# A change to a kernel

A Trainium2 kernel in raw Bass for eight cores. Each change is traced through the code before it is run; then its result is given, and at the end why.

## The inputs

From the reference program:

~~~python
D_MODEL = 1024
BATCH = 4
SEQ = 4096
DEPTH = 2
N_MIXERS = 2
MLSTM_HEADS = 4
MLSTM_DQK = D_MODEL // (2 * MLSTM_HEADS)
MLSTM_DV = D_MODEL // MLSTM_HEADS
MLSTM_QK = MLSTM_HEADS * MLSTM_DQK
MLSTM_V = MLSTM_HEADS * MLSTM_DV
MLSTM_IN = 2 * MLSTM_QK + 2 * MLSTM_V + 2 * MLSTM_HEADS
CHUNK = 64
SCONV_WIDTH = D_MODEL
CONV_K = 3
D_FF = 2816
EPS = 1e-6
def setup_inputs(seed: int = 0) -> dict:
    key = jax.random.key(seed)
    ks = jax.random.split(key, 24)
    f32 = jnp.float32
    def nrm(k, shape, scale):
        return jax.random.normal(k, shape, f32) * scale
    def gain(k, shape):
        return 1.0 + 0.02 * jax.random.normal(k, shape, f32)
    b_i = 0.1 * jax.random.normal(ks[3], (MLSTM_HEADS,), f32)
    b_f = 3.0 + 0.5 * jax.random.normal(ks[4], (MLSTM_HEADS,), f32)
    return {
        "x": jax.random.normal(ks[0], (BATCH, SEQ, D_MODEL), f32),
        "l0_norm_mix": gain(ks[1], (D_MODEL,)),
        "l0_mlstm_w_in": nrm(ks[2], (D_MODEL, MLSTM_IN), D_MODEL ** -0.5),
        "l0_mlstm_b_gates": jnp.concatenate([b_i, b_f]),
        "l0_mlstm_head_norm": gain(ks[5], (MLSTM_HEADS, MLSTM_DV)),
        "l0_mlstm_w_out": nrm(ks[6], (MLSTM_V, D_MODEL), MLSTM_V ** -0.5),
        "l0_norm_ffn": gain(ks[7], (D_MODEL,)),
        "l0_ffn_w_up": nrm(ks[8], (D_MODEL, 2 * D_FF), D_MODEL ** -0.5),
        "l0_ffn_conv_w": nrm(ks[9], (CONV_K, 2 * D_FF), CONV_K ** -0.5),
        "l0_ffn_conv_b": nrm(ks[10], (2 * D_FF,), 0.02),
        "l0_ffn_w_down": nrm(ks[11], (D_FF, D_MODEL), D_FF ** -0.5),
        "l1_norm_mix": gain(ks[12], (D_MODEL,)),
        "l1_sconv_w_in": nrm(ks[13], (D_MODEL, 3 * SCONV_WIDTH), D_MODEL ** -0.5),
        "l1_sconv_conv_w": nrm(ks[14], (CONV_K, SCONV_WIDTH), CONV_K ** -0.5),
        "l1_sconv_conv_b": nrm(ks[15], (SCONV_WIDTH,), 0.02),
        "l1_sconv_w_out": nrm(ks[16], (SCONV_WIDTH, D_MODEL), SCONV_WIDTH ** -0.5),
        "l1_norm_ffn": gain(ks[17], (D_MODEL,)),
        "l1_ffn_w_up": nrm(ks[18], (D_MODEL, 2 * D_FF), D_MODEL ** -0.5),
        "l1_ffn_conv_w": nrm(ks[19], (CONV_K, 2 * D_FF), CONV_K ** -0.5),
        "l1_ffn_conv_b": nrm(ks[20], (2 * D_FF,), 0.02),
        "l1_ffn_w_down": nrm(ks[21], (D_FF, D_MODEL), D_FF ** -0.5),
        "final_norm": gain(ks[22], (D_MODEL,)),
    }
~~~

## The kernel

This version passes the check below. Parts that the changes do not touch are left out, as marked.

~~~python
import math
import numpy as np
from contextlib import ExitStack
import concourse.bass as bass
import concourse.mybir as mybir
from concourse.bass_utils import run_bass_kernel_spmd
F32 = mybir.dt.float32
BF16 = mybir.dt.bfloat16
AF = mybir.ActivationFunctionType
ALU = mybir.AluOpType
NCORES = 8
D = 1024
KC = 8
NTOK = 2048
HALO = 8
XW = HALO + NTOK
NPC = 16
NPRE = NPC * 128
PAD = 120
DFF = 2816
NFB = 22
EPS = 1e-6
SLOT = 18432
FFN_GROUPS = [(0, 5), (5, 10), (10, 16), (16, 22)]
SC_GROUPS = [(0, 4), (4, 8)]
TILES = [(4, 415), (415, 826), (826, 1237), (1237, 1648), (1648, 2056)]
XB = 413
V_G = 0
V_FC = 40
V_SC = V_FC + 352
V_HN = V_SC + 32
V_BG = V_HN + 8
V_FLAG = V_BG + 8
# ... lines 34 to 152 stand in the diff
                except Exception:
                    pass
                if ins.is_dma:
                    inst.then_inc(ins.sem, 16)
                elif ins.signals:
                    inst.then_inc(engsem[e], 1)
            if e == "sp":
# ... lines 160 to 166 stand in the diff
            @block.scalar
            def _(h):
                run("act", h)
            @block.vector
            def _(h):
                run("dve", h)
            @block.gpsimd
            def _(h):
                run("pool", h)
            @block.sync
# ... lines 177 to 184 stand in the diff
    xm = dt_in("xm", [D, XW])
    xp = dt_in("xp", [NPRE, D])
    vec_d = dt_in("vec", [128, NV])
# ... lines 188 to 197 left out
    with ExitStack() as st:
        P = Prog(nc, st)
        sb = lambda n, s, d: st.enter_context(nc.sbuf_tensor(n, s, d))
        X = sb("X", [128, KC, XW], F32)
        RA = sb("RA", [128, 2 * SLOT], BF16)
        CX = sb("CX", [128, 5 * KC * XB], BF16)
        NSC = 8960
        SC = sb("SC", [128, NSC], F32)
        vec = sb("vecs", [128, NV], F32)
        cf = sb("cfs", [128, 384], F32)
        cb = sb("cbs", [128, 256], BF16)
        ones_bf = sb("ones_bf", [128, 128], BF16)
        invd_bf = sb("invd_bf", [128, 128], BF16)
        banks = [st.enter_context(nc.psum_tensor("B%d" % i, [128, 512], F32)) for i in range(8)]
        bankbf = [b[:].bitcast(BF16) for b in banks]
        tri = cf[:, 0:128]
        trir = cf[:, 128:256]
# ... lines 215 to 225 stand in the diff
            if bias is not None:
# ... lines 227 to 246 stand in the diff
            def __init__(self, lo, hi):
# ... lines 248 to 260 left out
        def k3(ap, k):
            return ap.rearrange("p (k n) -> p k n", k=k)
# ... lines 263 to 270 left out
        slot = [RA[:, 0:SLOT], RA[:, SLOT:2 * SLOT]]
        Wq = k3(slot[0][:, 0:16448], KC)
        Wo = k3(slot[1][:, 0:8192], KC)
        Wout = k3(slot[1][:, 8192:16384], KC)
        w0v = kview(w0_in)
        xmv = kview(xm)
        UW = [384, 256]
        xn = [k3(CX[:, 0:3072], KC), k3(CX[:, 3304:3304 + 2048], KC)]
        og = [k3(CX[:, 6608:6608 + 3072], KC), k3(CX[:, 9680:9680 + 2048], KC)]
        hs0 = k3(CX[:, 11728:11728 + 3072], KC)
        bm = Bump(0, NSC)
        hs1 = k3(bm.b(2048), KC)
        hs = [hs0, hs1]
        qT = [k3(bm.b(4 * UW[i]), 4) for i in range(2)]
        kT = [k3(bm.b(4 * UW[i]), 4) for i in range(2)]
# ... lines 286 to 288 left out
        hst = [slot[1][:, 16384:17408], slot[1][:, 17408:18432]]
        C_f = bm.f(1024)
        C_bf = CX[:, 14800:14800 + 1024]
        sqs = [bm.b(264) for _ in range(4)] + [CX[:, 5352 + 264 * i:5352 + 264 * (i + 1)] for i in range(4)]
        rstd = bm.f(264)
# ... lines 294 to 296 left out
        n_bf = bm.b(4)
# ... lines 298 to 300 left out
        scl = bm.f(4)
# ... lines 302 to 309 left out
        xT = [k3(xTb[:, 1024 * i:1024 * (i + 1)], KC) for i in range(2)]
        ZT = [X[:, 6 + i // 4, XH + 256 * (i % 4):XH + 256 * (i % 4 + 1)].bitcast(BF16) for i in range(8)]
        pre_keys = ["xs%d" % i for i in range(NXS)] + ["xT0", "xT1"] + ["ZT%d" % i for i in range(8)]
# ... lines 313 to 319 stand in the diff
        units = [dict(c0=0, n=264, off=PAD, lcs=[0, 128, 256])]
        for k in range(7):
            units.append(dict(c0=264 + 256 * k, n=256, off=0, lcs=[0, 128]))
# ... lines 323 to 325 left out
        def load_x(U):
            c0, n = units[U]["c0"], units[U]["n"]
            wk = xkeys(c0, c0 + n)
            if c0 >= XH:
                wk = wk + pre_keys
# ... lines 331 to 333 left out
        DMA("pool", cb[:], cb_d, [], ["cb"], "cb")
        DMA("pool", Wq[:, :, 2048:2056], w0v[:, :, 3072:3080], [], ["w_g"], "w_g")
        DMA("pool", Wq[:, :, 512:1024], w0v[:, :, 512:1024], [], ["w_k"], "w_k")
# ... lines 337 to 345 stand in the diff
            b, s, i = j % NXS, psm[j % 4], NPC - 1 - j
            ACT(xt[i], xs[b], AF.Square, ["xs%d" % b], ["xt%d" % i, "pss%d" % (j % 4)], scale=1.0 / 32.0, accum_out=s["ss"][:, 0:1])
            ACT(s["rs"][:, 0:1], s["ss"][:, 0:1], AF.Ln, ["pss%d" % (j % 4)], ["prs%d" % (j % 4)], bias=EPS)
# ... lines 349 to 393 left out
        def tick(k=1):
            while k > 0 and bgq:
                bgq.pop(0)()
                k -= 1
# ... lines 398 to 409 stand in the diff
                bk = fbank()
                for kc in range(KC):
                    MM(banks[bk][:, 0:n], invd_bf[:], sqs[kc][:, 0:n], kc == 0, kc == KC - 1, ["sq%d" % kc, "invd"], ["B%d" % bk])
                ACT(rstd[:, 0:n], banks[bk][:, 0:n], AF.Ln, ["B%d" % bk], ["rstd"], bias=EPS)
                ACT(rstd[:, 0:n], rstd[:, 0:n], AF.Exp, ["rstd"], ["rstd"], scale=-0.5)
            def ap(kc):
# ... lines 416 to 422 stand in the diff
        nfb = [3]
# ... lines 424 to 432 left out
        def proj_mm(bk, W, base, blist, n, src, wkeys, skeys):
# ... lines 434 to 440 stand in the diff
                bl, n, off = blocks(U)
                b = bl[gi]
# ... lines 443 to 453 stand in the diff
            def f():
                P.lbl = "OG(%d,%d)" % (U, gi)
                bl, n, off = blocks(U)
                b = bl[gi]
                pr = U % 2
                bk = fbank()
# ... lines 460 to 471 stand in the diff
            def f():
                P.lbl = "WO(%d,%d)" % (U, gi)
                bl, n, off = blocks(U)
                b = bl[gi]
# ... lines 476 to 484 stand in the diff
        CFK = ["Cf%d" % h for h in range(4)]
        def G(c):
            P.lbl = "G(%d)" % c
            U, lc = chunks[c]
# ... lines 489 to 495 stand in the diff
            if c == 0:
                TS(sm["l4"], sm["l4"], vec[:, V_PM:V_PM + 1], ALU.mult, ["l4%d" % cp, "vec"], ["l4%d" % cp])
# ... lines 498 to 509 left out
        def V(c, half):
            P.lbl = "V(%d,%d)" % (c, half)
            U, lc = chunks[c]
            pr, cp = U % 2, c % 2
# ... lines 514 to 520 stand in the diff
        def KT(c):
            P.lbl = "KT(%d)" % c
# ... lines 523 to 529 stand in the diff
            U, lc = chunks[c]
# ... lines 531 to 537 stand in the diff
            U, lc = chunks[c]
            pr, cp = U % 2, c % 2
            for h in range(4):
                bk = 4 + h // 2
# ... lines 542 to 552 stand in the diff
            sm = small[cp]
            TT(dab, banks[7][:, 272:276], sm["E"][:, 4:8], ALU.mult, ["B7", "E%d" % cp], ["dab"])
# ... lines 555 to 558 left out
            for h in range(4):
                bk = 4 + h // 2
                ACT(junk, banks[bk][:, (h % 2) * 256:(h % 2) * 256 + 256], AF.Square, ["B%d" % bk, "d2"], ["junk", "ssr%d" % cp],
                    scale=d2[:, h:h + 1], accum_out=sm["ssr"][:, h:h + 1])
# ... lines 563 to 569 left out
        def HST(c):
            P.lbl = "HST(%d)" % c
            cp = c % 2
# ... lines 573 to 579 stand in the diff
            E = small[cp]["E"]
# ... lines 581 to 604 left out
        def HT(c):
            P.lbl = "HT(%d)" % c
# ... lines 607 to 614 stand in the diff
# ... lines 615 to 622 left out
        P.lbl = "pre_n"
# ... lines 624 to 636 left out
        P.lbl = "pre_C"
# ... lines 638 to 645 left out
        for U in range(2, NU):
# ... lines 647 to 658 left out
        for U in range(1, NU):
# ... lines 660 to 676 left out
        XN = [k3(CX[:, k * KC * XB:(k + 1) * KC * XB], KC) for k in range(5)]
        nx = dict(sq=None, rstd=None)
        def norm_tile(k, gcol, xnkeys, final=False):
            a, b = TILES[k]
            if final:
                a = max(a, HALO)
            elif k == 0:
# ... lines 684 to 690 stand in the diff
            def step(kc):
                def f():
# ... lines 693 to 699 stand in the diff
                        MM(banks[bk][:, 0:n], invd_bf[:], sq2[m % NSQ][:, 0:n], m == 0, m == KC - 1, ["nsq%d" % (m % NSQ), "invd"], ["B%d" % bk])
                return f
# ... lines 702 to 723 stand in the diff
            elif k > 0:
# ... lines 725 to 731 left out
        TW = 414
        ag = [bf.f(TW), bf.f(TW)]
# ... lines 734 to 745 stand in the diff
        phases = [("ffn", 0, FFN_GROUPS), ("sconv", 1, SC_GROUPS), ("ffn", 1, FFN_GROUPS)]
# ... lines 747 to 753 stand in the diff
            b0, b1 = grp[gi]
            nb = b1 - b0
            s = slot[i % 2]
            P.lbl = "load_w(%d)" % i
            sk = SKEYS[i] if i < 2 else ["wu%d" % (i - 2), "wd%d" % (i - 2)]
            npart = 2 if kind == "ffn" else 3
            src = kview(w_up[layer]) if kind == "ffn" else kview(w1_in)
            stride = DFF if kind == "ffn" else D
            aps = []
            for part in range(npart):
                ap = k3(s[:, part * KC * nb * 128:(part + 1) * KC * nb * 128], KC)
                DMA("pool", ap, src[:, :, part * stride + b0 * 128:part * stride + b1 * 128], [], sk + ["wu%d" % i], "slot%du" % (i % 2))
                aps.append(ap)
            d_ap = k3(s[:, npart * KC * nb * 128:npart * KC * nb * 128 + nb * 1024], nb)
            dsrc = w_dn[layer] if kind == "ffn" else w1_out
            DMA("pool", d_ap, dsrc[b0 * 128:b1 * 128, :].rearrange("(j p) n -> p j n", p=128), [], ["wd%d" % i], "slot%dd" % (i % 2))
            W[i] = dict(parts=aps, down=d_ap, nb=nb, b0=b0)
        for c in range(NCH):
            U, lc = chunks[c]
            nxt = c + 1 if c + 1 < NCH else None
            fl = list(fill.get(c, []))
# ... lines 775 to 782 left out
            if last_in_U and U + 2 < NU:
# ... lines 784 to 790 stand in the diff
# ... lines 791 to 801 left out
            if nxt is not None:
                V(nxt, 0)
# ... lines 804 to 810 stand in the diff
            tick()
            if nxt is not None:
# ... lines 813 to 820 left out
# ... lines 821 to 827 stand in the diff
# ... lines 828 to 835 left out
        def start_norm(k, gcol, final=False, keys=()):
            pre, fin, post = norm_tile(k, gcol, list(keys), final)
            def fin2():
                fin()
                postq.extend(post)
            def lastf():
                pre[-1]()
                dnq.append(fin2)
            preq.extend(pre[:-1] + [lastf])
        upc = [0]
        dnc = [0]
        def up(i, k):
# ... lines 848 to 850 left out
            o0, o1 = TILES[k]
# ... lines 852 to 858 stand in the diff
            dl = down_list(i, k)
            for j in range(w["nb"]):
                par = upc[0] % 2
                upc[0] += 1
                bks = {}
                for q in order:
# ... lines 865 to 867 left out
# ... lines 868 to 874 stand in the diff
                        base = V_FC + layer * 176
                        dst = (ag[par], av[par])[q]
                        nm = ("ag%d" if q == 0 else "av%d") % par
# ... lines 878 to 883 left out
                        if q == 1:
                            ACT(sg[par][:, 0:no], ag[par][:, 0:no], AF.Silu, ["ag%d" % par], ["sg%d" % par])
# ... lines 886 to 892 stand in the diff
                        wc = [vec[:, V_SC + blk * 3 + t:V_SC + blk * 3 + t + 1] for t in range(3)]
                        bc = vec[:, V_SC + 24 + blk:V_SC + 24 + blk + 1]
                        cx, ck, yy, yk = ag[par], "ag%d" % par, av[par], "av%d" % par
                        TT(cx[:, 0:n], cx[:, 0:n], banks[bk][:, 0:n], ALU.mult, [ck, "B%d" % bk], [ck])
                        ACT(yy[:, 0:no], cx[:, 2:n], AF.Identity, [ck, "vec"], [yk], scale=wc[2], bias=bc)
# ... lines 898 to 904 stand in the diff
# ... lines 905 to 909 left out
        def down_list(i, k):
            pi, gi = seqg[i]
            kind, layer, grp = phases[pi]
# ... lines 913 to 919 stand in the diff
                def f(dc=dc):
# ... lines 921 to 923 left out
# ... lines 924 to 931 stand in the diff
        nx["bank"] = 7
        nx["sq"] = nx["sq"] + [bf.b(416) for _ in range(2)]
# ... lines 934 to 940 stand in the diff
# ... lines 941 to 982 left out
        P.emit(final_waits=["yout"])
# ... lines 984 to 990 left out
    cb = np.concatenate([np.eye(128, dtype=np.float32), tri], axis=1)
# ... lines 992 to 996 left out
    for i, nm in enumerate(["l0_norm_mix", "l0_norm_ffn", "l1_norm_mix", "l1_norm_ffn", "final_norm"]):
# ... lines 998 to 1017 left out
    cf, cb = make_consts()
    wnames = ["l0_w_in", "l0_w_out", "l0_w_up", "l0_w_down", "l1_w_in", "l1_w_out", "l1_w_up", "l1_w_down"]
    src = {"l0_w_in": "l0_mlstm_w_in", "l0_w_out": "l0_mlstm_w_out", "l0_w_up": "l0_ffn_w_up", "l0_w_down": "l0_ffn_w_down",
           "l1_w_in": "l1_sconv_w_in", "l1_w_out": "l1_sconv_w_out", "l1_w_up": "l1_ffn_w_up", "l1_w_down": "l1_ffn_w_down"}
# ... lines 1022 to 1041 left out
~~~

## The check

Each version is built for the chip and then run in the instruction-level simulator with its race detector on. The run must end, and the outputs must be finite and agree with the reference within bounds. A version can fail by a data race, a semaphore race, a deadlock, NaN or inf, wrong values, a read of memory that it has not written, or a refusal by the build. The simulator fills memory that was never written with NaN and refuses most reads of bytes that still belong to an earlier tile. The race detector takes semaphore waits and drains, with what follows from them, as order. Queue order serves between TensorE's matmuls and transposes, except in the row-tile case below; on another engine it does not order a compute instruction's write after an earlier compute instruction's read, whatever the distance. It also counts as data races, when nothing orders them, two engines on one PSUM bank and 32-partition quadrant, reads included; two matmuls from different row tiles of one tiling mode into one bank and quadrant; and two Pool instructions in which different Q7 cores both read or both write the same 16 partitions, the cores being counted from each operand's start partition. A wait on an engine's compute instruction covers its earlier compute instructions. Most reads of SBUF or PSUM bytes last written under another tensor's name are refused, padding included.

## Change 1, to the kernel above

~~~diff
--- before.py
+++ after.py
@@ -34,119 +34,196 @@
 V_PM = V_FLAG + 1
 NV = V_PM + 1
 class Instr:
-    __slots__ = ("eng", "fn", "deps", "signals", "sigval", "is_dma", "sem", "semval", "idx", "semkey", "lbl")
+    __slots__ = ("eng", "fn", "deps", "is_dma", "sem", "semval", "semkey", "lbl", "cost", "prio", "glue", "table", "nbytes",
+                 "left", "users", "ready", "end", "pos", "rank", "signals", "sigval", "waits", "known", "seq")
 class Prog:
     ENGS = ("pe", "act", "dve", "pool", "sp")
+    HOP = 0.2
+    STICK = 60
     def __init__(self, nc, stack):
         self.nc = nc
         self.stack = stack
-        self.lists = {e: [] for e in self.ENGS}
+        self.all = []
         self.last_w = {}
         self.readers = {}
         self.dma_sems = {}
+        self.last_dma = {}
         self.engsem = {}
-        self.fence = []
-        self.fenced = {e: True for e in self.ENGS}
         self.lbl = ""
         self.names = {}
         self.alias = {}
+        self.boost = 0
     def _sem(self, name):
         return self.stack.enter_context(self.nc.semaphore(name))
-    def set_fence(self):
-        self.fence = []
-        for e in self.ENGS:
-            if self.lists[e]:
-                self.fence.append(self.lists[e][-1])
-            self.fenced[e] = False
-    def add(self, eng, fn, reads=(), writes=(), dma_sem=None):
+    def add(self, eng, fn, reads=(), writes=(), dma_sem=None, cost=0.2, glue=False, table=None, nbytes=0):
         ins = Instr()
-        ins.eng = eng
-        ins.fn = fn
-        ins.signals = False
-        ins.sigval = 0
-        ins.is_dma = dma_sem is not None
-        ins.idx = len(self.lists[eng])
-        ins.sem = None
-        ins.semval = 0
-        ins.semkey = dma_sem
-        ins.lbl = self.lbl
+        ins.eng, ins.fn, ins.is_dma, ins.semkey = eng, fn, dma_sem is not None, dma_sem
+        ins.sem, ins.semval, ins.lbl, ins.cost, ins.table, ins.nbytes = None, 0, self.lbl, cost, table, nbytes
+        ins.prio, ins.glue = len(self.all) - self.boost, None
         extra = []
         for k in writes:
             extra += self.alias.pop(k, [])
         if extra:
             writes = list(writes) + extra
-        deps = []
-        seen = set()
-        def dep(d, force=False):
-            if d is None or id(d) in seen:
-                return
-            seen.add(id(d))
-            if (not force) and (not d.is_dma) and d.eng == eng and not ins.is_dma:
-                if eng == "pe":
-                    return
-                if ins.idx - d.idx > 3:
-                    return
-            if d.is_dma and ins.is_dma and d.semkey == ins.semkey:
-                return
-            deps.append(d)
-            if not d.is_dma:
-                d.signals = True
+        deps = {}
         for k in reads:
-            dep(self.last_w.get(k))
+            d = self.last_w.get(k)
+            if d is not None:
+                deps[id(d)] = d
         for k in writes:
-            dep(self.last_w.get(k))
-            rd = self.readers.get(k)
-            if rd:
-                for r in rd.values():
-                    dep(r)
-        if not self.fenced[eng] and eng in ("pe", "act", "dve"):
-            self.fenced[eng] = True
-            for f in self.fence:
-                if f.eng != eng or f.is_dma:
-                    dep(f, force=True)
-        ins.deps = deps
+            d = self.last_w.get(k)
+            if d is not None:
+                deps[id(d)] = d
+            for d in self.readers.get(k, ()):
+                deps[id(d)] = d
+        order = None
         if ins.is_dma:
             if dma_sem not in self.dma_sems:
                 self.dma_sems[dma_sem] = [self._sem("d_" + str(dma_sem)), 0]
             ent = self.dma_sems[dma_sem]
             ent[1] += 16
-            ins.sem = ent[0]
-            ins.semval = ent[1]
+            ins.sem, ins.semval = ent[0], ent[1]
+            order = self.last_dma.get(dma_sem)
+            if order is not None:
+                deps[id(order)] = order
+            self.last_dma[dma_sem] = ins
+        ins.deps = list(deps.values())
         for k in reads:
-            rd = self.readers.setdefault(k, {})
-            rd[("dma", id(ins)) if ins.is_dma else eng] = ins
+            self.readers.setdefault(k, []).append(ins)
         for k in writes:
             self.last_w[k] = ins
-            self.readers[k] = {}
-        self.lists[eng].append(ins)
+            self.readers[k] = []
+        if glue:
+            self.all[-1].glue = ins
+        self.all.append(ins)
         return ins
+    def order(self):
+        glued = set(id(i.glue) for i in self.all if i.glue is not None)
+        for i in self.all:
+            i.left, i.users, i.ready, i.end, i.pos = len(i.deps), [], 0.0, None, -1
+        for i in self.all:
+            for d in i.deps:
+                d.users.append(i)
+        wait = {e: [] for e in self.ENGS}
+        cand = {e: [] for e in self.ENGS}
+        free = {e: 0.0 for e in self.ENGS}
+        soon = {e: math.inf for e in self.ENGS}
+        table = None
+        bus = 0.0
+        n = 0
+        def offer(i):
+            if id(i) not in glued:
+                wait[i.eng].append(i)
+                soon[i.eng] = min(soon[i.eng], i.ready)
+        for k, i in enumerate(self.all):
+            i.seq = k
+        for i in self.all:
+            if i.left == 0:
+                offer(i)
+        lists = {e: [] for e in self.ENGS}
+        total = len(self.all)
+        while n < total:
+            best = None
+            for e in self.ENGS:
+                if cand[e]:
+                    s = free[e]
+                elif wait[e]:
+                    s = max(free[e], soon[e])
+                else:
+                    continue
+                if best is None or s < best[0]:
+                    best = (s, e)
+            s, e = best
+            if soon[e] <= s + 1e-9:
+                cand[e] += [x for x in wait[e] if x.ready <= s + 1e-9]
+                wait[e] = [x for x in wait[e] if x.ready > s + 1e-9]
+                soon[e] = min([x.ready for x in wait[e]], default=math.inf)
+            c = cand[e]
+            i = min(c, key=lambda x: (x.prio, x.seq))
+            if e == "act" and i.table not in (None, table):
+                same = [x for x in c if x.table in (None, table) and x.prio < i.prio + self.STICK]
+                if same:
+                    i = min(same, key=lambda x: (x.prio, x.seq))
+            c.remove(i)
+            while i is not None:
+                t = max(free[e], i.ready)
+                if e == "act" and i.table is not None and i.table != table:
+                    t += 1.3 if table is not None else 0.0
+                    table = i.table
+                free[e] = t + i.cost
+                if i.is_dma:
+                    bus = max(bus, t + i.cost + 1.0) + i.nbytes / 1.0e6 / (0.21 if e == "sp" else 0.15)
+                    i.end = bus + 1.0
+                else:
+                    i.end = t + i.cost
+                i.pos = len(lists[e])
+                i.rank = n
+                lists[e].append(i)
+                n += 1
+                for u in i.users:
+                    u.left -= 1
+                    hop = self.HOP if (u.eng != e or i.is_dma) else (0.0 if e == "pe" else 0.1)
+                    at = i.end + hop
+                    if i.is_dma and u.is_dma and u.semkey == i.semkey:
+                        at = t + i.cost
+                    u.ready = max(u.ready, at)
+                    if u.left == 0:
+                        offer(u)
+                i = i.glue
+                if i is not None:
+                    assert i.left == 0 and i.eng == e
+        self.lists = lists
+        self.span = max(i.end for i in self.all)
+    def sync(self):
+        know = {e: {} for e in self.ENGS}
+        for i in self.all:
+            i.signals = False
+        for i in sorted(self.all, key=lambda x: x.rank):
+            k = know[i.eng]
+            need = {}
+            for d in i.deps:
+                if d.is_dma:
+                    if i.is_dma and d.semkey == i.semkey:
+                        continue
+                    key, v = ("d", d.semkey), d.semval
+                else:
+                    if d.eng == i.eng and not i.is_dma:
+                        if i.eng == "pe" or i.pos - d.pos > 3:
+                            continue
+                    key, v = ("e", d.eng), d.pos + 1
+                if key not in need or need[key][0] < v:
+                    need[key] = (v, d)
+            i.waits = []
+            for key, (v, d) in sorted(need.items(), key=lambda x: -x[1][1].rank):
+                if k.get(key, 0) >= v:
+                    continue
+                i.waits.append(d)
+                if not d.is_dma:
+                    d.signals = True
+                for kk, vv in d.known.items():
+                    if k.get(kk, 0) < vv:
+                        k[kk] = vv
+                k[key] = v
+            i.known = dict(k)
     def emit(self, final_waits=()):
-        nc = self.nc
+        self.order()
+        self.sync()
         for e in self.ENGS:
             self.engsem[e] = self._sem("e_" + e)
             cnt = 0
             for ins in self.lists[e]:
-                if ins.signals and not ins.is_dma:
+                if ins.signals:
                     cnt += 1
                     ins.sigval = cnt
         engsem = self.engsem
         lists = self.lists
         def run(e, handle):
-            waited = {}
             for ins in lists[e]:
-                needs = {}
-                for d in ins.deps:
+                for d in ins.waits:
                     if d.is_dma:
-                        s, v = d.sem, d.semval
+                        handle.wait_ge(d.sem, d.semval)
                     else:
-                        s, v = engsem[d.eng], d.sigval
-                    key = id(s)
-                    if key not in needs or needs[key][1] < v:
-                        needs[key] = (s, v)
-                for key, (s, v) in needs.items():
-                    if waited.get(key, 0) < v:
-                        handle.wait_ge(s, v)
-                        waited[key] = v
+                        handle.wait_ge(engsem[d.eng], d.sigval)
                 inst = ins.fn(handle)
                 try:
                     self.names[str(inst.ins.name)] = ins.lbl
@@ -160,7 +237,7 @@
                 for k in final_waits:
                     ent = self.dma_sems[k]
                     handle.wait_ge(ent[0], ent[1])
-        with nc.Block() as block:
+        with self.nc.Block() as block:
             @block.tensor
             def _(h):
                 run("pe", h)
@@ -177,8 +254,8 @@
             def _(h):
                 run("sp", h)
 CUTS = sorted(set([0, 2, XW] + [264 + 256 * i for i in range(8)] + [a for a, _ in TILES]))
-def xkeys(c0, c1):
-    return ["X%d" % a for a, b in zip(CUTS[:-1], CUTS[1:]) if a < c1 and b > c0]
+def xkeys(c0, c1, kcs=range(KC)):
+    return ["X%d_%d" % (a, kc) for a, b in zip(CUTS[:-1], CUTS[1:]) if a < c1 and b > c0 for kc in kcs]
 def build_program():
     nc = bass.Bass("TRN2", target_bir_lowering=False)
     dt_in = lambda n, s: nc.dram_tensor(n, s, F32, kind="ExternalInput").ap()
@@ -215,11 +292,14 @@
         ones_f = cf[:, 256:384]
         ident = cb[:, 0:128]
         maskc = cb[:, 128:256]
-        def MM(out, lhsT, rhs, start, stop, reads, writes):
-            P.add("pe", lambda e: e.matmul(out, lhsT=lhsT, rhs=rhs, start=start, stop=stop), reads, writes)
+        def free(ap):
+            return math.prod(ap.shape[1:])
+        def MM(out, lhsT, rhs, start, stop, reads, writes, cost=None):
+            P.add("pe", lambda e: e.matmul(out, lhsT=lhsT, rhs=rhs, start=start, stop=stop), reads, writes,
+                  cost=cost or max(0.026, free(out) / 2400.0))
         def TR(out, in_, reads, writes):
-            P.add("pe", lambda e: e.transpose(out, in_, ident), list(reads) + ["cb"], writes)
-        def ACT(out, in_, func, reads, writes, scale=None, bias=None, accum_out=None):
+            P.add("pe", lambda e: e.transpose(out, in_, ident), list(reads) + ["cb"], writes, cost=0.056)
+        def ACT(out, in_, func, reads, writes, scale=None, bias=None, accum_out=None, glue=False):
             kw = {}
             if scale is not None:
                 kw["scale"] = scale
@@ -227,20 +307,26 @@
                 kw["bias"] = bias
             if accum_out is not None:
                 kw["accum_out"] = accum_out
-            P.add("act", lambda e: e.activation(out=out, in_=in_, func=func, **kw), reads, writes)
+            table = {AF.Exp: "e", AF.Ln: "e", AF.Silu: "s"}.get(func)
+            cost = 0.2 + 0.0008 * free(out) + (0.2 if accum_out is not None else 0.0) + (0.16 if func == AF.Identity else 0.0)
+            P.add("act", lambda e: e.activation(out=out, in_=in_, func=func, **kw), reads, writes, cost=cost, table=table, glue=glue)
         def TT(out, in0, in1, op, reads, writes, eng="dve"):
-            P.add(eng, lambda e: e.tensor_tensor(out=out, in0=in0, in1=in1, op=op), reads, writes)
+            cost = 0.15 + 0.0011 * free(out) if eng == "dve" else 0.1 + 0.0021 * free(out)
+            P.add(eng, lambda e: e.tensor_tensor(out=out, in0=in0, in1=in1, op=op), reads, writes, cost=cost)
         def TS(out, in0, s1, op0, reads, writes, s2=None, op1=None):
+            cost = 0.16 + 0.0007 * free(out)
             if op1 is None:
-                P.add("dve", lambda e: e.tensor_scalar(out=out, in0=in0, scalar1=s1, scalar2=None, op0=op0), reads, writes)
+                P.add("dve", lambda e: e.tensor_scalar(out=out, in0=in0, scalar1=s1, scalar2=None, op0=op0), reads, writes, cost=cost)
             else:
-                P.add("dve", lambda e: e.tensor_scalar(out=out, in0=in0, scalar1=s1, scalar2=s2, op0=op0, op1=op1), reads, writes)
+                P.add("dve", lambda e: e.tensor_scalar(out=out, in0=in0, scalar1=s1, scalar2=s2, op0=op0, op1=op1), reads, writes, cost=cost)
         def STT(out, in0, scalar, in1, op0, op1, reads, writes):
-            P.add("dve", lambda e: e.scalar_tensor_tensor(out=out, in0=in0, scalar=scalar, in1=in1, op0=op0, op1=op1), reads, writes)
+            P.add("dve", lambda e: e.scalar_tensor_tensor(out=out, in0=in0, scalar=scalar, in1=in1, op0=op0, op1=op1), reads, writes,
+                  cost=0.16 + 0.0012 * free(out))
         def CP(out, in_, reads, writes):
-            P.add("dve", lambda e: e.tensor_copy(out=out, in_=in_), reads, writes)
+            P.add("dve", lambda e: e.tensor_copy(out=out, in_=in_), reads, writes, cost=0.15 + 0.0011 * free(out))
         def DMA(eng, out, in_, reads, writes, sem):
-            P.add(eng, lambda e: e.dma_start(out=out, in_=in_), reads, writes, dma_sem=sem)
+            P.add(eng, lambda e: e.dma_start(out=out, in_=in_), reads, writes, dma_sem=sem, cost=0.1 if eng == "sp" else 0.9,
+                  nbytes=128 * free(out) * (4 if eng == "sp" else 2))
         def MEMSET(eng, ap, v, writes):
             P.add(eng, lambda e: e.memset(ap, v), [], writes)
         class Bump:
@@ -313,7 +399,8 @@
         kw_keys = ["pkw%d" % i for i in range(NPC)]
         xt_keys = ["xt%d" % i for i in range(NPC)]
         for U in range(2):
-            P.alias["og%d" % U] = list(kw_keys)
+            for vb in range(8):
+                P.alias["og%d_%d" % (U, vb)] = list(kw_keys)
         P.alias["hs0"] = list(kw_keys)
         def load_xs(i, b):
             DMA("sp", xs[b], xp[128 * i:128 * (i + 1), :], [], ["xs%d" % b], "xs%d" % b)
@@ -337,9 +424,9 @@
         for j in range(2, NXS):
             load_xs(NPC - 1 - j, j % NXS)
         MEMSET("dve", lacc, 0.0, ["lacc"])
-        MEMSET("pool", xn[0][:, :, 0:PAD], 0.0, ["xn0"])
-        MEMSET("pool", qT[0][:, :, 0:PAD], 0.0, ["qT0"])
-        MEMSET("pool", kT[0][:, :, 0:PAD], 0.0, ["kT0"])
+        MEMSET("pool", xn[0][:, :, 0:PAD], 0.0, ["xn0_%d" % kc for kc in range(KC)])
+        MEMSET("pool", qT[0][:, :, 0:PAD], 0.0, ["qT0_%d" % h for h in range(4)])
+        MEMSET("pool", kT[0][:, :, 0:PAD], 0.0, ["kT0_%d" % h for h in range(4)])
         LNS = math.log(128.0 ** 0.5)
         def pre_load(j):
             P.lbl = "pre_load(%d)" % j
@@ -398,12 +485,11 @@
         def norm_unit(U):
             g = units[U]
             c0, n, off, pr = g["c0"], g["n"], g["off"], U % 2
-            rk = xkeys(c0, c0 + n)
             def sq(kc):
                 def f():
                     P.lbl = "normU_sq(%d)" % U
                     xin = X[:, kc, c0:c0 + n]
-                    TT(sqs[kc][:, 0:n], xin, xin, ALU.mult, rk, ["sq%d" % kc], eng="pool")
+                    TT(sqs[kc][:, 0:n], xin, xin, ALU.mult, xkeys(c0, c0 + n, [kc]), ["sq%d" % kc], eng="pool")
                 return f
             def mm():
                 P.lbl = "normU_mm(%d)" % U
@@ -416,7 +502,7 @@
                 def f():
                     P.lbl = "normU_ap(%d)" % U
                     STT(xn[pr][:, kc, off:off + n], X[:, kc, c0:c0 + n], vec[:, V_G + kc:V_G + kc + 1], rstd[:, 0:n],
-                        ALU.mult, ALU.mult, rk + ["rstd", "vec"], ["xn%d" % pr])
+                        ALU.mult, ALU.mult, xkeys(c0, c0 + n, [kc]) + ["rstd", "vec"], ["xn%d_%d" % (pr, kc)])
                 return f
             return [sq(kc) for kc in range(KC)] + [mm], [ap(kc) for kc in range(KC)]
         fcnt = [0]
@@ -434,7 +520,7 @@
             for x_, blk in enumerate(blist):
                 for kc in range(KC):
                     MM(banks[bk][:, x_ * n:(x_ + 1) * n], W[:, kc, base + blk * 128:base + (blk + 1) * 128], src(kc),
-                       kc == 0, kc == KC - 1, wkeys + skeys, ["B%d" % bk])
+                       kc == 0, kc == KC - 1, wkeys + [skeys % kc], ["B%d" % bk])
         def QK(U, gi):
             def f():
                 P.lbl = "QK(%d,%d)" % (U, gi)
@@ -443,11 +529,11 @@
                 pr = U % 2
                 bk = fbank()
                 isk = b[0] >= 4
-                proj_mm(bk, Wq, 0, b, n, lambda kc: xn[pr][:, kc, off:off + n], ["w_k" if isk else "w_q"], ["xn%d" % pr])
+                proj_mm(bk, Wq, 0, b, n, lambda kc: xn[pr][:, kc, off:off + n], ["w_k" if isk else "w_q"], "xn%d_%%d" % pr)
                 t = kT if isk else qT
                 h0 = b[0] % 4
                 dst = t[pr][:, h0:h0 + len(b), off:off + n]
-                ACT(dst, k3(banks[bk][:, 0:len(b) * n], len(b)), AF.Copy, ["B%d" % bk], [("kT%d" if isk else "qT%d") % pr])
+                ACT(dst, k3(banks[bk][:, 0:len(b) * n], len(b)), AF.Copy, ["B%d" % bk], [("kT%d_%d" if isk else "qT%d_%d") % (pr, h0 + x_) for x_ in range(len(b))])
                 tick()
             return f
         def OG(U, gi):
@@ -460,12 +546,12 @@
                 w = len(b) * n
                 t = ogt[gi % 2][:, 0:w]
                 tk = "ogt%d" % (gi % 2)
-                proj_mm(bk, Wo, 0, b, n, lambda kc: xn[pr][:, kc, off:off + n], ["slot1a"], ["xn%d" % pr])
+                proj_mm(bk, Wo, 0, b, n, lambda kc: xn[pr][:, kc, off:off + n], ["slot1a"], "xn%d_%%d" % pr)
                 ACT(t, banks[bk][:, 0:w], AF.Exp, ["B%d" % bk], [tk], scale=-1.0)
                 ACT(t, t, AF.Ln, [tk], [tk], bias=1.0)
                 ACT(t, t, AF.Exp, [tk], [tk], scale=-1.0)
                 for x_, vb in enumerate(b):
-                    TS(og[pr][:, vb, off:off + n], t[:, x_ * n:(x_ + 1) * n], vec[:, V_HN + vb:V_HN + vb + 1], ALU.mult, [tk, "vec"], ["og%d" % pr])
+                    TS(og[pr][:, vb, off:off + n], t[:, x_ * n:(x_ + 1) * n], vec[:, V_HN + vb:V_HN + vb + 1], ALU.mult, [tk, "vec"], ["og%d_%d" % (pr, vb)])
                 tick()
             return f
         def WO(U, gi):
@@ -476,9 +562,9 @@
                 pr = U % 2
                 c0 = units[U]["c0"]
                 bk = fbank()
-                proj_mm(bk, Wout, 0, b, n, lambda kc: hs[pr][:, kc, off:off + n], ["slot1b"], ["hs%d" % pr])
+                proj_mm(bk, Wout, 0, b, n, lambda kc: hs[pr][:, kc, off:off + n], ["slot1b"], "hs%d" % pr + "%.0s")
                 dst = X[:, b[0]:b[0] + len(b), c0:c0 + n]
-                xk = xkeys(c0, c0 + n)
+                xk = xkeys(c0, c0 + n, b)
                 TT(dst, dst, k3(banks[bk][:, 0:len(b) * n], len(b)), ALU.add, ["B%d" % bk] + xk, xk)
                 tick()
             return f
@@ -489,7 +575,7 @@
             pr, cp = U % 2, c % 2
             sm = small[cp]
             for kc in range(KC):
-                MM(banks[7][:, 256:264], xn[pr][:, kc, lc:lc + 128], Wq[:, kc, 2048:2056], kc == 0, kc == KC - 1, ["xn%d" % pr, "w_g"], ["B7"])
+                MM(banks[7][:, 256:264], xn[pr][:, kc, lc:lc + 128], Wq[:, kc, 2048:2056], kc == 0, kc == KC - 1, ["xn%d_%d" % (pr, kc), "w_g"], ["B7"])
             TT(sm["gl"], banks[7][:, 256:264], vec[:, V_BG:V_BG + 8], ALU.add, ["B7", "vec"], ["gl%d" % cp])
             ACT(sm["e4"], sm["gl"][:, 4:8], AF.Exp, ["gl%d" % cp], ["e4%d" % cp], scale=-1.0)
             ACT(sm["l4"], sm["e4"], AF.Ln, ["e4%d" % cp], ["l4%d" % cp], bias=1.0)
@@ -514,7 +600,7 @@
             bk = fbank()
             for kc in range(KC):
                 MM(banks[bk][:], xn[pr][:, kc, lc:lc + 128], Wq[:, kc, 1024 + 512 * half:1536 + 512 * half], kc == 0, kc == KC - 1,
-                   ["xn%d" % pr, "w_v"], ["B%d" % bk])
+                   ["xn%d_%d" % (pr, kc), "w_v"], ["B%d" % bk])
             TT(k3(Vs[cp][:, 512 * half:512 * half + 512], 2), k3(banks[bk][:], 2), bcl(small[cp]["E"][:, 2 * half:2 * half + 2], 2, 256),
                ALU.mult, ["B%d" % bk, "E%d" % cp], ["v%d_%d" % (cp, half)])
             tick()
@@ -523,7 +609,7 @@
             U, lc = chunks[c]
             pr, cp = U % 2, c % 2
             for h in range(4):
-                TR(bankbf[7][:, h * 128:(h + 1) * 128], kT[pr][:, h, lc:lc + 128], ["kT%d" % pr], ["B7"])
+                TR(bankbf[7][:, h * 128:(h + 1) * 128], kT[pr][:, h, lc:lc + 128], ["kT%d_%d" % (pr, h)], ["B7"])
             TT(k3(kwt[cp], 4), k3(bankbf[7][:, 0:512], 4), bcl(small[cp]["E"][:, 8:12], 4, 128), ALU.mult, ["B7", "E%d" % cp], ["kw%d" % cp])
         def S(c):
             P.lbl = "S(%d)" % c
@@ -531,7 +617,7 @@
             pr, cp = U % 2, c % 2
             for h in range(4):
                 MM(banks[3][:, h * 128:(h + 1) * 128], kT[pr][:, h, lc:lc + 128], qT[pr][:, h, lc:lc + 128], True, True,
-                   ["kT%d" % pr, "qT%d" % pr], ["B3"])
+                   ["kT%d_%d" % (pr, h), "qT%d_%d" % (pr, h)], ["B3"])
             TT(k3(SmT[cp], 4), k3(banks[3][:], 4), bcm(maskc, 4, 128), ALU.mult, ["B3", "cb"], ["SmT%d" % cp])
         def NUM(c):
             P.lbl = "NUM(%d)" % c
@@ -542,11 +628,11 @@
                 o = banks[bk][:, (h % 2) * 256:(h % 2) * 256 + 256]
                 MM(o, SmT[cp][:, h * 128:(h + 1) * 128], Vs[cp][:, h * 256:(h + 1) * 256], True, False,
                    ["SmT%d" % cp, "v%d_%d" % (cp, h // 2)], ["B%d" % bk])
-                MM(o, qT[pr][:, h, lc:lc + 128], C_bf[:, h * 256:(h + 1) * 256], False, True, ["qT%d" % pr, "Cbf"], ["B%d" % bk])
+                MM(o, qT[pr][:, h, lc:lc + 128], C_bf[:, h * 256:(h + 1) * 256], False, True, ["qT%d_%d" % (pr, h), "Cbf"], ["B%d" % bk])
             for h in range(4):
                 o = banks[7][:, 272 + h:273 + h]
                 MM(o, SmT[cp][:, h * 128:(h + 1) * 128], small[cp]["eb"][:, h:h + 1], True, False, ["SmT%d" % cp, "eb%d" % cp], ["B7"])
-                MM(o, qT[pr][:, h, lc:lc + 128], n_bf[:, h:h + 1], False, True, ["qT%d" % pr, "nbf"], ["B7"])
+                MM(o, qT[pr][:, h, lc:lc + 128], n_bf[:, h:h + 1], False, True, ["qT%d_%d" % (pr, h), "nbf"], ["B7"])
         def SSQ(c):
             P.lbl = "SSQ(%d)" % c
             cp = c % 2
@@ -573,7 +659,7 @@
             for h in range(4):
                 bk = 4 + h // 2
                 ACT(hst[cp][:, h * 256:(h + 1) * 256], banks[bk][:, (h % 2) * 256:(h % 2) * 256 + 256], AF.Copy,
-                    ["B%d" % bk, "scl"], ["hst%d" % cp], scale=scl[:, h:h + 1])
+                    ["B%d" % bk, "scl"], ["hst%d_%d" % (cp, h)], scale=scl[:, h:h + 1])
         def DC(c):
             P.lbl = "DC(%d)" % c
             cp = c % 2
@@ -607,8 +693,8 @@
             U, lc = chunks[c]
             pr, cp = U % 2, c % 2
             for vb in range(8):
-                TR(bankbf[3][:, vb * 128:(vb + 1) * 128], hst[cp][:, vb * 128:(vb + 1) * 128], ["hst%d" % cp], ["B3"])
-            TT(hs[pr][:, :, lc:lc + 128], k3(bankbf[3][:, 0:1024], 8), og[pr][:, :, lc:lc + 128], ALU.mult, ["B3", "og%d" % pr], ["hs%d" % pr])
+                TR(bankbf[3][:, vb * 128:(vb + 1) * 128], hst[cp][:, vb * 128:(vb + 1) * 128], ["hst%d_%d" % (cp, vb // 2)], ["B3"])
+            TT(hs[pr][:, :, lc:lc + 128], k3(bankbf[3][:, 0:1024], 8), og[pr][:, :, lc:lc + 128], ALU.mult, ["B3"] + ["og%d_%d" % (pr, vb) for vb in range(8)], ["hs%d" % pr])
         bgq += sum(norm_unit(0), [])
         for fb in range(KC):
             bk = fbank()
@@ -684,7 +770,6 @@
                 a -= 2
             n = b - a
             off = 0 if (k == 0 or final) else 2
-            rk = xkeys(a, b)
             sq2, rst, bk = nx["sq"], nx["rstd"], nx["bank"]
             NSQ = len(sq2)
             LAG = min(2, NSQ - 1)
@@ -693,7 +778,7 @@
                     if kc < KC:
                         P.lbl = "normT_sq(%d)" % k
                         xin = X[:, kc, a:b]
-                        TT(sq2[kc % NSQ][:, 0:n], xin, xin, ALU.mult, rk, ["nsq%d" % (kc % NSQ)], eng="pool")
+                        TT(sq2[kc % NSQ][:, 0:n], xin, xin, ALU.mult, xkeys(a, b, [kc]), ["nsq%d" % (kc % NSQ)], eng="pool")
                     if kc >= LAG:
                         m = kc - LAG
                         P.lbl = "normT_mm(%d)" % k
@@ -702,22 +787,24 @@
             def fin():
                 P.lbl = "normT_r(%d)" % k
                 ACT(rst[:, 0:n], banks[bk][:, 0:n], AF.Ln, ["B%d" % bk], ["nrstd"], bias=EPS)
-                ACT(rst[:, 0:n], rst[:, 0:n], AF.Exp, ["nrstd"], ["nrstd"], scale=-0.5)
+                ACT(rst[:, 0:n], rst[:, 0:n], AF.Exp, ["nrstd"], ["nrstd"], scale=-0.5, glue=True)
             def ap(kc):
                 def f():
                     P.lbl = "normT_ap(%d)" % k
+                    rk = xkeys(a, b, [kc])
                     if final:
                         o, wk = X[:, kc, a:b], rk
                     else:
-                        o, wk = XN[k][:, kc, off:off + n], ["XN%d" % k] + xnkeys
+                        o, wk = XN[k][:, kc, off:off + n], ["XN%d_%d" % (k, kc)] + xnkeys
                     STT(o, X[:, kc, a:b], vec[:, gcol + kc:gcol + kc + 1], rst[:, 0:n], ALU.mult, ALU.mult, rk + ["nrstd", "vec"], wk)
                 return f
             def halo():
                 P.lbl = "normT_halo(%d)" % k
-                CP(XN[k][:, :, 0:2], XN[k - 1][:, :, XB - 2:XB], ["XN%d" % (k - 1)], ["XN%d" % k] + xnkeys)
+                CP(XN[k][:, :, 0:2], XN[k - 1][:, :, XB - 2:XB], ["XN%d_%d" % (k - 1, kc) for kc in range(KC)],
+                   ["XN%d_%d" % (k, kc) for kc in range(KC)] + xnkeys)
             def out():
                 yv = kview(y)
-                DMA("sp", yv[:, :, a - HALO:b - HALO], X[:, :, a:b], rk, [], "yout")
+                DMA("sp", yv[:, :, a - HALO:b - HALO], X[:, :, a:b], xkeys(a, b), [], "yout")
             post = [ap(kc) for kc in range(KC)]
             if final:
                 post.append(out)
@@ -734,12 +821,12 @@
         av = [bf.f(TW), bf.f(TW)]
         sg = [bf.b(TW), bf.b(TW)]
         H = [k3(bf.b(6 * TW), 6) for _ in range(2)]
-        mix_keys = (["hs1", "qT0", "qT1", "kT0", "kT1", "v0_0", "v0_1", "v1_0", "v1_1", "kw0", "kw1", "SmT0", "SmT1", "Cf0", "Cf1", "Cf2", "Cf3", "Cbf",
+        mix_keys = (["hs1", "v0_0", "v0_1", "v1_0", "v1_1", "kw0", "kw1", "SmT0", "SmT1", "Cf0", "Cf1", "Cf2", "Cf3", "Cbf",
                      "rstd", "ogt0", "ogt1", "junk", "nf", "nbf", "dab", "d2", "scl"]
+                    + ["%s%d_%d" % (t_, i, h) for t_ in ("qT", "kT") for i in range(2) for h in range(4)]
                     + ["sq%d" % i for i in range(8)] + [k_ + str(i) for k_ in ("gl", "e4", "l4", "A", "E", "eb", "ssr") for i in range(2)])
-        for k_ in ("ag", "av", "sg", "H"):
-            for i in range(2):
-                P.alias["%s%d" % (k_, i)] = list(mix_keys)
+        for k_ in ["ag0", "ag1", "av0", "av1", "sg0", "sg1"] + ["H%d_%d" % (i, j) for i in range(2) for j in range(6)]:
+            P.alias[k_] = list(mix_keys)
         def push_norm_mixer(k, keys):
             pre, fin, post = norm_tile(k, V_G + 8, keys)
             bgq.extend(pre + [fin] + post)
@@ -747,7 +834,7 @@
         seqg = [(pi, gi) for pi, ph in enumerate(phases) for gi in range(len(ph[2]))]
         gidx = {pg: i for i, pg in enumerate(seqg)}
         W = {}
-        SKEYS = [["w_g", "w_k", "w_v", "w_q"], ["slot1a", "slot1b", "hst0", "hst1"]]
+        SKEYS = [["w_g", "w_k", "w_v", "w_q"], ["slot1a", "slot1b"] + ["hst%d_%d" % (i, h) for i in range(2) for h in range(4)]]
         def load_w(i):
             pi, gi = seqg[i]
             kind, layer, grp = phases[pi]
@@ -784,7 +871,7 @@
                 bgq += nu_ap
             if c == 14:
                 nfb[0] = 2
-                push_norm_mixer(0, ["xn0"])
+                push_norm_mixer(0, ["xn0_%d" % kc for kc in range(KC)])
             NN(c)
             NUM(c)
             SSQ(c)
@@ -804,7 +891,7 @@
                 V(nxt, 1)
                 if c == 15:
                     load_w(0)
-                    push_norm_mixer(1, ["xn1"] + ["sq%d" % i for i in range(4, 8)])
+                    push_norm_mixer(1, ["xn1_%d" % kc for kc in range(KC)] + ["sq%d" % i for i in range(4, 8)])
             if c == 0:
                 F(99)
             HT(c)
@@ -821,7 +908,7 @@
             if last_in_U:
                 tick(99)
         tick(99)
-        push_norm_mixer(2, ["og0", "og1"])
+        push_norm_mixer(2, ["og%d_%d" % (i, vb) for i in range(2) for vb in range(8)])
         for i in range(4):
             WO(NU - 1, i)()
             tick(4)
@@ -852,7 +939,7 @@
             no = o1 - o0
             n = no + 2
             hp = (i * 5 + k) % 2
-            hb, hkey = H[hp], "H%d" % hp
+            hb, hkey = H[hp], "H%d" % hp + "_%d"
             nparts = 2 if kind == "ffn" else 3
             nbk = 4 if kind == "ffn" else 5
             order = [0, 1] if kind == "ffn" else [1, 2, 0]
@@ -868,7 +955,7 @@
                     bks[q] = bk
                     for kc in range(KC):
                         MM(banks[bk][:, 0:n], w["parts"][q][:, kc, j * 128:(j + 1) * 128], XN[k][:, kc, 0:n], kc == 0, kc == KC - 1,
-                           ["wu%d" % i, "XN%d" % k], ["B%d" % bk])
+                           ["wu%d" % i, "XN%d_%d" % (k, kc)], ["B%d" % bk])
                     P.lbl = "conv(%d,%d)" % (i, k)
                     blk = w["b0"] + j
                     if kind == "ffn":
@@ -886,7 +973,7 @@
                         STT(dst[:, 0:no], pb[:, 1:n - 1], wc[1], dst[:, 0:no], ALU.mult, ALU.add, [bn, "vec", nm], [nm])
                         STT(dst[:, 0:no], pb[:, 0:n - 2], wc[0], dst[:, 0:no], ALU.mult, ALU.add, [bn, "vec", nm], [nm])
                         if q == 1:
-                            TT(hb[:, j, 0:no], sg[par][:, 0:no], dst[:, 0:no], ALU.mult, ["sg%d" % par, nm], [hkey], eng="pool")
+                            TT(hb[:, j, 0:no], sg[par][:, 0:no], dst[:, 0:no], ALU.mult, ["sg%d" % par, nm], [hkey % j], eng="pool")
                     elif q == 1:
                         ACT(ag[par][:, 0:n], banks[bk][:, 0:n], AF.Copy, ["B%d" % bk], ["ag%d" % par])
                     elif q == 2:
@@ -898,7 +985,7 @@
                         STT(yy[:, 0:no], cx[:, 1:n - 1], wc[1], yy[:, 0:no], ALU.mult, ALU.add, [ck, "vec", yk], [yk])
                         STT(yy[:, 0:no], cx[:, 0:n - 2], wc[0], yy[:, 0:no], ALU.mult, ALU.add, [ck, "vec", yk], [yk])
                     else:
-                        TT(hb[:, j, 0:no], av[par][:, 0:no], banks[bk][:, 2:n], ALU.mult, ["av%d" % par, "B%d" % bk], [hkey])
+                        TT(hb[:, j, 0:no], av[par][:, 0:no], banks[bk][:, 2:n], ALU.mult, ["av%d" % par, "B%d" % bk], [hkey % j])
                     utick()
                 if kind == "sconv":
                     for _ in range(2):
@@ -913,7 +1000,7 @@
             o0, o1 = TILES[k]
             no = o1 - o0
             hp = (i * 5 + k) % 2
-            hb, hkey = H[hp], "H%d" % hp
+            hb, hkey = H[hp], "H%d" % hp + "_%d"
             dbk = [4, 5, 6] if kind == "ffn" else [5, 6]
             out = []
             for dc in range(8):
@@ -924,8 +1011,8 @@
                     dnc[0] += 1
                     for j in range(w["nb"]):
                         MM(banks[bk][:, 0:no], w["down"][:, j, dc * 128:(dc + 1) * 128], hb[:, j, 0:no], j == 0, j == w["nb"] - 1,
-                           ["wd%d" % i, hkey], ["B%d" % bk])
-                    xk = xkeys(o0, o1)
+                           ["wd%d" % i, hkey % j], ["B%d" % bk])
+                    xk = xkeys(o0, o1, [dc])
                     TT(X[:, dc, o0:o1], X[:, dc, o0:o1], banks[bk][:, 0:no], ALU.add, ["B%d" % bk] + xk, xk)
                 out.append(f)
             return out
@@ -934,7 +1021,7 @@
         for i in (2, 3):
             P.alias["nsq%d" % i] = list(mix_keys)
         GC = [V_G + 8, V_G + 16, V_G + 24, V_G + 32]
-        start_norm(3, GC[0], keys=["og1", "hs0"])
+        start_norm(3, GC[0], keys=["og1_%d" % vb for vb in range(8)] + ["hs0"])
         steps = [(i, k) for i in range(len(seqg)) for k in range(5)]
         def after_down(i, k):
             pi, gi = seqg[i]
~~~

### Trace

1. Hunks in order.
 - `Prog`: per-engine program-order lists become `self.all`, `order()` (list scheduler) and `sync()` (wait pruning). The fence is removed. `last_dma` is added, and readers become full lists.
 - `xkeys`: keys are now per 128-row block of X.
 - Helpers: costs, the ACT table name, and `glue`.
 - Aliases `og`, `hs0`, and the memset keys of xn/qT/kT are split.
 - norm_unit, QK, OG, WO, G, V, KT, S, NUM, HST, HT: finer keys for xn, qT, kT, og, hst and X, with the same banks and addresses.
 - norm_tile: `XN%d_%d` keys, and Exp glued to Ln.
 - `mix_keys`, `SKEYS` and the H aliases follow the split. `load_w` itself has no changed line.
 - Fills, up and down: H and XN keys per block.

2. Builder core. Does `order()` finish? It issues an instruction only when `left == 0`, and each dependency points to an earlier entry of `self.all`, so the graph has no cycle. `rank` is a topological order and each engine's list follows it, so semaphore waits always point at lower ranks. That closes the deadlock question for the printed structure.

3. Glue. `fin` adds Ln writing `nrstd`, then Exp with `glue=True`, so `self.all[-1]` is the Ln and its `glue` is the Exp. Exp reads B-free operands: `nrstd` in, `nrstd` out. Its dependencies are the Ln (last writer of `nrstd`) and no readers, because the Ln's write emptied them. After the Ln is placed, `u.left` is 0, `offer` skips it as glued, and `assert i.left == 0 and i.eng == e` holds. Closed.

4. Key strings. `"hs%d" % pr + "%.0s"` then `skeys % kc` gives "hs0" or "hs1", since `%.0s` prints nothing. `"xn%d_%%d" % pr` gives "xn0_%d". hst is written as `hst%d_%d` with h for 256 columns, and HT reads block vb as `vb // 2`: 128*vb lies in head vb//2. H is written with `hkey % j` and read with `hkey % j`. xn's padding memset writes all eight kc keys. `xkeys(c0, c0 + n, b)` matches the WO rows `b[0]:b[0]+len(b)`. These close.

5. PSUM. Every matmul of a chain writes `B%d`, so it depends on the previous one. A second group in the same bank comes after the first in added order, and the evacuating read lies between them. Chains cannot interleave within a bank. Closed for the printed users of B3 to B7.

6. DMA ordering in `add`. A DMA takes as `order` only the previous DMA with the same `dma_sem`. Before the change, the list of an engine was program order, so a DMA also came after every wait that its queue had executed for earlier entries. Now nothing in `order()` keeps two instructions of one engine in program order unless a key or a shared semaphore links them. Question: does any instruction rely on the queue order alone?

7. `load_w`, printed in full. The up-projection pieces: `DMA("pool", ap, ..., [], sk + ["wu%d" % i], "slot%du" % (i % 2))`. For i=0, `sk` is `["w_g", "w_k", "w_v", "w_q"]`, so the first piece depends on all readers of Wq. The second piece depends on the first through the key and semaphore, which keeps it behind. Those pieces are protected.
 The down piece is `DMA("pool", d_ap, dsrc..., [], ["wd%d" % i], "slot%dd" % (i % 2))`. It writes only the key `wd0` for i=0. `wd0` has no earlier writer or reader, and no printed alias names it. Its semaphore is `slot0d`, not `slot0u`, so `last_dma` gives None. Its dependency list is empty.

8. What it overwrites. For i=0 the group is (0, 5), nb=5. The offset is 2*8*5*128 = 10240, with length 5*1024 = 5120, so it covers slot[0] columns 10240 to 15360. Wq is `slot[0][:, 0:16448]` as 8 rows of 2056. Column 10240 is kc=4, column 2016; 15360 is kc=7, column 968. So kc 5 and 6 are wholly covered, along with parts of 4 and 7. Those weights are read by QK, G and V on TensorE up to the last chunks.
 For i=1 (5, 10) the same columns of slot[1] fall in Wout (8192 to 16384), read by WO until unit NU-1.

9. In the earlier version this was safe because `load_w(0)` put the down piece behind the up pieces on the pool queue, and the first up piece waited for the Wq readers. Does the new scheduler keep that? At the start `if i.left == 0: offer(i)` offers the down piece of i=0 with `ready` 0.0. When the pool engine is picked, `i = min(c, key=lambda x: (x.prio, x.seq))` chooses the lowest priority number among instructions already ready. The down piece has a large number, so it yields only while something else is ready. There is no window or lower bound on time.

10. Can the pool engine stay occupied until the up pieces go? Its other printed work is the opening weight DMAs (0.9 each), the memsets, and the squares. `normU_sq` needs X, which needs a modelled DMA: unit 0 alone is 128*8*264*4 bytes, about 1.08 MB, about 5 µs of `bus`, behind xs loads. The squares of unit 1 write `sq0`.. again and so need unit 0's matmuls; later units also need the WO/mixer progress that drives their buffers. In any such gap `cand["pool"]` holds only the `wd` DMAs, and one is taken. The first up piece cannot become ready until the last Wq reader has been scheduled, since it depends on them. So the down piece certainly precedes it.

11. Does `sync()` add a wait anyway? It walks `i.deps` only, which is empty for i=0, so `i.waits` is empty. The DMA starts with only whatever the pool queue has waited for. PE's early reads of Wq by `pre_GK` are ordered neither before nor after it. The Trainium skill's DMA page says that ordering comes from completion semaphores only, so neither those reads nor the earlier Wq load, unless waited for, are separated from it.

12. Later groups. The down piece of i=2 has only the order dependency on i=0's, which becomes ready at `t + i.cost`, and `sync()` skips the same-semkey wait. Its range is 12288 to 18432 in slot[0], overlapping wd0's 12288 to 15360, while the down matmuls of group 0 have not run. i=3 covers 12288 to 18432 of slot[1], where hst0 and hst1 (16384 to 18432) are written by ACT. Several DMAs on `slot0d` would also be issued before PE waits for 16. That wait comes after the whole mixer, so the Wq conflict is met earlier.

13. Same-engine skips. `i.pos - d.pos > 3: continue` remains for ACT, DVE and pool, including write after read, and distances now come from the new positions. The reordering may expose further unordered write-after-read pairs, such as pool squares against pool squares. The generated order cannot be computed by hand, so this stays possible rather than certain.

14. Weighing. Steps 2 to 5 close the build, deadlock and key questions. Step 7 is certain on any schedule that gives the pool engine one idle moment before the last Wq reader, and step 10 shows such moments from the opening loads on. The DMA into slot[0] columns 10240 to 15360 then conflicts with TensorE's reads of Wq. Values would be wrong as well, but the detector meets the unordered pair first. The distance rule ranks behind. The forecast is a data race on the weight slots.

Verdict before the run: it fails with a data race (chance of passing: 4 in 100).

### Result

The version failed with a data race.

~~~text
RaceCondition: Single-core race (core 0)
WRITE(RA) without proper synchronization with prior op WRITE(RA) that updates d_w_g to 16, but this WRITE only waited on d_w_g >= 0. Both are SDMA packets (numbered per (queue, engine) ring, over the whole run, in the order their producers registered them): prior is packets on SWDGE queue 0 (qPoolDynamic) engines 0,1,2,3,4,5,6,7,8,9,10,11,12,13,14,15 (#1 on engine 0); current is packets on SWDGE queue 0 (qPoolDynamic) engines 0,1,2,3,4,5,6,7,8,9,10,11,12,13,14,15 (#4 on engine 0): same ring (engine 0), but no packet from #1 up to (not including) #4 carries DMB or WB, and a bit on the later pac [cut]
Prior Instruction I-18592 :  PL DMACopy out=[dt.bfloat16@RA_set+2048:[[36864, 128], [2056, 8], [1, 8]]] in=[dt.float32@l0_w_in_set+3072:[[3080, 128], [394240, 8], [1, 8]]] queue=qPoolDynamic mode=Copy oob_is_err=True cce_op=AluOpType.bypass single_packet=False ant_dge_precooked=False  update:S[d_w_g]+=16
Current Instruction I-18598 :  PL DMACopy out=[dt.bfloat16@RA_set+10240:[[36864, 128], [1024, 5], [1, 1024]]] in=[dt.float32@l0_w_down_set:[[1024, 128], [131072, 5], [1, 1024]]] queue=qPoolDynamic mode=Copy oob_is_err=True cce_op=AluOpType.bypass single_packet=False ant_dge_precooked=False  update:S[d_slot0d]+=16
~~~

## Trying a fix

Steps 7 and 11 found it: I-18598, `d_slot0d`, writes RA from 10240 without waiting for `d_w_g`, I-18592's load. The down piece needs `sk`. Program order was also relied on by the distance skip (step 13) and, likely, by two engines' reads of one bank; both get waits.

~~~diff
--- before.py
+++ after.py
@@ -68,4 +68,8 @@
         deps = {}
         for k in reads:
+            if k[0] == "B":
+                for r in self.readers.get(k, ()):
+                    if r.eng != eng:
+                        deps[id(r)] = r
             d = self.last_w.get(k)
             if d is not None:
@@ -189,5 +193,5 @@
                 else:
                     if d.eng == i.eng and not i.is_dma:
-                        if i.eng == "pe" or i.pos - d.pos > 3:
+                        if i.eng == "pe":
                             continue
                     key, v = ("e", d.eng), d.pos + 1
@@ -854,5 +858,5 @@
             d_ap = k3(s[:, npart * KC * nb * 128:npart * KC * nb * 128 + nb * 1024], nb)
             dsrc = w_dn[layer] if kind == "ffn" else w1_out
-            DMA("pool", d_ap, dsrc[b0 * 128:b1 * 128, :].rearrange("(j p) n -> p j n", p=128), [], ["wd%d" % i], "slot%dd" % (i % 2))
+            DMA("pool", d_ap, dsrc[b0 * 128:b1 * 128, :].rearrange("(j p) n -> p j n", p=128), [], sk + ["wd%d" % i], "slot%dd" % (i % 2))
             W[i] = dict(parts=aps, down=d_ap, nb=nb, b0=b0)
         for c in range(NCH):
~~~

With `sk`, each down piece follows the last up piece of its group, whose first piece waited for the slot's old loads and readers; this also orders reuse of `slot0d` and `slot1d`. The added dependencies all point backwards, so no cycle arises, and waits already known are still pruned. The remaining risk is a buffer in the left-out lines that shares bytes without sharing a key and was kept safe only by queue order. Chance of passing: 66 in 100.

The patched version passed the check.

The run confirms the patch as a whole, not on a chip. It cures the fault but adds more order than needed: the down piece waits for the last up piece to land, though their bytes differ, so that overlap of loads is given up. "Program order was also relied on by the distance skip" is not shown: the skip counts places in the engine's queue, `idx` before the change and `pos` after it, and this run does not tell whether the new order exposed a pair. The bank-read hunk guesses at left-out lines; neither extra hunk is proven.

## Why change 1 failed

The rule comes from the new code: `order()` keeps two instructions of one queue in program order only where `deps` link them. Formerly the pool list kept program order, and the down piece stood behind up pieces that had waited for Wq's readers. A chip would be harmed (not run): the Trainium skill's DMA page says that one queue does not hold a later DMA's write until an earlier DMA's write has landed, and TensorE still needs the overwritten Wq.

The trace in hindsight. Steps 7 to 11 decided it. Step 14 put forward the TensorE reads, a conflict that exists but was not the one reported.

Step 10 is false in "Its other printed work is the opening weight DMAs (0.9 each), the memsets, and the squares": the pool also runs the `hb` products with `eng="pool"`. The conclusion stands, though its gap argument leaned partly on left-out loads.

Step 5 is false in "the evacuating read lies between them": `S`, `KT` and `NUM` put several heads' groups into one bank before a single evacuation. The chains still cannot interleave, because every matmul and transpose there writes the bank's key. Step 1 is false in counting the alias `hs0` among those split: its line is unchanged, and of the two only the `og` alias was split.

Step 12's conflict in later groups is closed in the patched version: a down piece follows its group's up pieces, the first of which waits for the users of `wu` and `wd` of i-2, or of the hst keys. Step 13's doubt is not settled by the patched version, which drops the distance skip for every engine but TensorE.

To carry over. When program-order queues are replaced by a scheduler that reorders by declared keys, check each instruction, DMA or not, that reuses a buffer under a new key for a dependency on the old contents' writers and readers, since queue position no longer supplies it.
